# A change to a kernel

A Trainium2 kernel in raw Bass. Each change is traced through the code before it is run; then its result is given, and at the end why.

## The inputs

From the reference program:

~~~python
D_MODEL = 1024
BATCH = 1
SEQ = 512
DEPTH = 1
HEAD_DIM = 64
D_MIX = D_MODEL
A_HEADS = D_MIX // 2 // HEAD_DIM
A_KV = A_HEADS // 4
B_HEADS = D_MIX // 2 // HEAD_DIM
B_KV = B_HEADS // 4
D_A = A_HEADS * HEAD_DIM
D_B = B_HEADS * HEAD_DIM
KV_A = A_KV * HEAD_DIM
KV_B = B_KV * HEAD_DIM
N_HEADS_TOTAL = A_HEADS + B_HEADS
SWA_WINDOW = 128
ATTN_BLOCK = 128
CMP_LEN = 32
CMP_STRIDE = 16
CMP_HIDDEN = 256
SEL_LEN = 64
SEL_TOPK = 16
NSA_WINDOW = 512
NSA_Q_CHUNK = 32
N_NSA_BRANCHES = 3
N_BUCKETS = 32
MAX_DISTANCE = 128
FORCE_BONUS = 1e4
EPS = 1e-6
PROJ_SIZES = (D_A, KV_A, KV_A, D_A,
              D_B, KV_B, KV_B, KV_B, KV_B, KV_B, KV_B, D_B, B_HEADS * N_NSA_BRANCHES)
D_PROJ = sum(PROJ_SIZES)
DEPTH_2 = 2
GRID_W = 64
CTX_LEN = 256
N_MIXERS = 4
NORM_EPS = 1e-6
ROPE_THETA = 10000.0
BLOCK = 128
NEG_INF = -1e30
DIFF_HEADS = D_MODEL // (2 * HEAD_DIM)
DIFF_V_DIM = 2 * HEAD_DIM
DIFF_QK_WIDTH = 2 * DIFF_HEADS * HEAD_DIM
DIFF_V_WIDTH = DIFF_HEADS * DIFF_V_DIM
def setup_inputs(seed=0):
    out = dict(first_inputs(seed))
    for name, value in second_inputs(seed + 1).items():
        if name != "x":
            out[name + "_2"] = value
    return out
def setup_inputs(seed=0):
    import zlib
    import numpy as np
    out = dict(_drawn_inputs(seed))
    spreads = {}
    factors = {'b_ada': 8.0,
     'norm_gain': 5.069,
     'b_nsa_gate': 8.0,
     'q_gain_a': 8.0,
     'k_gain_a': 8.0,
     'sinks': 30.008,
     'q_gain_b': 8.0,
     'k_gain_cmp': 8.0,
     'k_gain_sel': 8.0,
     'k_gain_win': 8.0,
     'cmp_pos_k': 8.0,
     'w_cmp_k1': 4.762,
     'w_cmp_k2': 4.931,
     'rel_bias': 3.548,
     'diff_q_norm_2': 8.0,
     'diff_k_norm_2': 8.0,
     'diff_lam_q1_2': 64.0,
     'diff_lam_k1_2': 64.0,
     'diff_lam_q2_2': 8.0,
     'diff_lam_k2_2': 8.0,
     'diff_subln_2': 30.443,
     'norm2_2': 8.0}
    for name, (base, spread) in spreads.items():
        noise = np.random.default_rng([zlib.crc32(name.encode()), seed]).standard_normal(out[name].shape)
        drawn = base * np.exp(spread * noise) if base else spread * noise
        out[name] = jnp.asarray(drawn.astype(out[name].dtype))
    for name, factor in factors.items():
        out[name] = (out[name] * factor).astype(out[name].dtype)
    return out
~~~

## The kernel

This version passes the check below. Parts that the changes do not touch are left out, as marked.

~~~python
from contextlib import ExitStack
import numpy as np
import concourse.bass as bass
from concourse import mybir
F32 = mybir.dt.float32
F32R = mybir.dt.float32r
ALU = mybir.AluOpType
ACT = mybir.ActivationFunctionType
AX = mybir.AxisListType
P = 128
D = 1024
S = 512
CTX = 256
KEYS = S + CTX
KT = D // P
QT = S // P
HD = 64
FF = 2816
FT = FF // P
NC = (S - 32) // 16 + 1
NCP = 32
# ... lines 22 to 31 left out
V_ADAB, V_POSK, V_POSV = 128, 224, 240
C_ID, C_BLK, C_ONE, C_ROT, C_MASK, C_HOT, C_HEAD, C_COS, C_SIN = 0, 128, 256, 384, 512, 768, 1408, 1424, 1680
C_KEEP = 768
C_ALL = 1936
STAGES = [
    ("x_in", 1, 0, 8, 0, 0),
    ("mods1", 1, 0, 0, 4, 0),
    ("norm_a", 1, 0, 0, 1, 0),
    ("ada_a", 1, 0, 0, 1, 0),
    ("kcvc", 1, 2, 2, 0, 0),
    ("z", 1, 8, 8, 0, 0),
# ... lines 43 to 49 stand in the diff
    ("wo1", 1, 4, 0, 0, 0),
    ("wo2", 1, 4, 0, 0, 0),
    ("ada5", 1, 0, 0, 2, 0),
    ("norm_d", 1, 0, 0, 1, 0),
# ... lines 54 to 68 left out
def starts():
# ... lines 70 to 74 left out
    out["end"] = (g, t, u, n, 0, 0, 0, 0)
    return out
START = starts()
P_Z, P_DIFF, P_UP = START["z"][0], START["diff"][0], START["up0"][0]
# ... lines 79 to 116 left out
TILES = [(g, k, a) for g in range(GROUPS) for k, a in (NEXT_TILES if g else FIRST_TILES)]
# ... lines 118 to 125 left out
def used_by(p):
    b, at = divmod(p - P_DIFF, 2)
# ... lines 128 to 133 left out
def roped_before(n):
    return sum(TILES[m][1] != "V" and TILES[m][2] != 2 for m in range(n))
# ... lines 136 to 148 left out
def splits_at(t):
# ... lines 150 to 152 left out
    for b in range(2, 3 * GROUPS):
        first = min(n for n in range(len(TILES)) if block_of(n) == b - 1) if b > 2 else 2
        out += [2 * b + i for i in range(2) if first + i == t]
    return out
def heads_at(t):
    return {30: [0, 1], 31: [2, 3], 34: [4], 35: [5], 38: [6], STEPS - 1: [7]}.get(t, [])
ATT = [(j, qt, g, 0) for j in range(4) for qt in range(QT) for g in range(2)]
N_A = len(ATT)
ATT += [(4 + j, qt, g, x) for j in range(4) for qt in range(QT) for x in (1, 2) for g in range(2)]
# ... lines 162 to 172 stand in the diff
OUT_STEPS = (0, 1, 3, 4)
def fill_norm(i):
    return sum(FILLS[n][0] != "V" for n in range(i))
def keys_normed(pp):
    return max(2, FILLS.index(("Q", pp - 4)) - 2)
# ... lines 178 to 182 left out
A_SLOTS = 3
def sums_before(n):
    return sum(16 if p[3] else 8 for p in PARTS[:n])
def sums_done(i):
    n, k = divmod(i, KT)
    return sums_before(n) + (2 * k + 2 if PARTS[n][3] else k + 1)
class At:
    def __init__(self, stage, i=0):
        self.g0, self.t0, self.u0, self.n0, self.pg, self.pt, self.pu, self.pn = START[stage]
        self.i, self.stage = i, stage
    def first(self):
        return self.stage in AFTER_NORM and self.i == 0
    def panel(self, j):
        return self.g0 + j + self.pg * self.i
    def tile_round(self, t):
        return (self.t0 + t) // 2 + (self.pt // 2) * self.i
    def small(self, u):
        return self.u0 + u + self.pu * self.i
    def norm(self, n):
        return self.n0 + n + self.pn * self.i
def wait(eng, sem, value):
    if isinstance(value, int) and value <= 0:
        return
    eng.wait_ge(sem, value)
def hybrid_then_diff_conv(nc, ins, consts, dist_rows, dist_table, out):
    with ExitStack() as ctx:
        def sb(name, shape, dt=F32, stack=ctx):
            return stack.enter_context(nc.sbuf_tensor(name, shape, dt))
        def sem(name):
            return ctx.enter_context(nc.semaphore(name))
# ... lines 213 to 218 left out
        CN = sb("CN", [P, C_KEEP])
        VT = sb("VT", [P, 256])
        AW = sb("AW", [P, A_SLOTS, 1024])
        AA = sb("AA", [P, 2, 1024])
        SQ = sb("SQ", [P, 2, S])
        RAW = sb("RAW", [P, 2, S])
        LT = sb("LT", [P, S])
        RS = sb("RS", [P, 2, S])
        SS = sb("SS", [P, S])
        GN = sb("GN", [P, 8])
        CS = sb("CS", [P, 24])
        M1 = sb("M1", [P, 24])
        M2 = sb("M2", [P, 12 * 8])
        MC = sb("MC", [P, 2 * 8])
# ... lines 233 to 238 left out
        GD = sb("GD", [P, 2, HD])
        DS = sb("DS", [P, 116])
        IDENT, BLK, ONES, ROT = (CN[:, c:c + P] for c in (C_ID, C_BLK, C_ONE, C_ROT))
# ... lines 242 to 252 left out
        AC = sb("AC", [P, 1024], F32, one)
# ... lines 254 to 328 left out
        PS = ctx.enter_context(nc.psum_tensor("PS", [P, 8, S], F32))
        SMALL = 7
        SIDE = 1
# ... lines 332 to 340 left out
        tile_done = sem("tile_done")
        acc_free = [sem(f"acc_free{b}") for b in range(2)]
        small_done, small_free = sem("small_done"), sem("small_free")
        sq_ready, raw_ready, rs_ready, nrm_out = sem("sq_ready"), sem("raw_ready"), sem("rs_ready"), sem("nrm_out")
# ... lines 345 to 351 stand in the diff
            "hid_act", "hid_turned", "hid_in", "cmp_k", "cmp_v", "cmp_raw", "cmp_ln", "cmp_sum", "vc_in"))
        dist_out = sem("dist_out")
        h_sq, ss_zero, ss_add = sem("h_sq"), sem("ss_zero"), sem("ss_add")
        ln_rs, ln_scale, ln_t, ln_hi, ln_lo = (sem(n) for n in ("ln_rs", "ln_scale", "ln_t", "ln_hi", "ln_lo"))
# ... lines 356 to 410 left out
        def tile_ready(eng, n):
            if last_of_block(n):
                eng.wait_ge(w_used, used_by(P_DIFF + 2 * block_of(n) + 1))
            else:
                eng.wait_ge(t_done, sum(not last_of_block(m) for m in range(n + 1)))
# ... lines 416 to 420 left out
        def tile_turned(eng, n):
            eng.wait_ge(x_done, TURNS.index(("T", n)) + 1)
        DS_MAX, DS_DEN, DS_DEN1, DS_REC, DS_COEF, DS_OSS, DS_OREC, DS_OT = 0, 8, 16, 18, 20, 24, 32, 40
        DS_OV, DS_ORS, DS_OSC, DS_SS, DS_RS, DS_LN, DS_OLN = 48, 56, 64, 72, 88, 104, 112
        def small(c, n=1):
            return DS[:, c:c + n]
# ... lines 427 to 444 left out
        def wait_accs(eng, stage):
            a = At(stage)
            for t in range(2):
                eng.wait_ge(acc_free[(a.t0 + t) % 2], a.tile_round(t))
# ... lines 449 to 472 left out
        def rows_in(eng, share):
            for v, src in small_rows()[share::2]:
# ... lines 475 to 479 left out
                eng.dma_start(dst, src).then_inc(vec_in, 16)
        @block.sync
        def _(sp):
# ... lines 483 to 491 left out
            def panel(a, j, src, kts=8, cols=P):
                s = a.panel(j) % 2
                wait(sp, w_lo, 2 * (a.panel(j) - 1))
                sp.dma_start(WS[:, s, 0:kts, 0:cols], src).then_inc(w_loaded[s], 16)
# ... lines 496 to 503 left out
            def hidden_in(q):
                w = ins[("w_cmp_k1", "w_cmp_v1")[q // 4]][0][4 * P * (q % 4):4 * P * (q % 4 + 1), :]
                wait(sp, m_lo, q)
                sp.dma_start(MW[:, :, :], w.rearrange("(k p) n -> p k n", p=P)).then_inc(m_loaded, 16)
            def head_pair(a, j, c):
                p = a.panel(j)
                wait(sp, w_lo, 2 * (p - 1))
# ... lines 511 to 538 left out
            for half in range(2):
                for c in range(4):
                    p = At("att").panel(8 + c) if half == 0 else At("w_out2").panel(c)
                    wait(sp, w_lo, 2 * (p - 1))
# ... lines 543 to 547 left out
            def staged(p, *parts):
                wait(sp, w_lo, 2 * (p - 1))
                stage = WS[:, p % 2, :, :].rearrange("p a b -> p (a b)").rearrange("p (k c) -> p k c", k=4)
                for c, n, src in parts:
                    sp.dma_start(stage[:, :, c:c + n], src).then_inc(w_loaded[p % 2], 16)
# ... lines 553 to 592 left out
        def _(pool):
# ... lines 594 to 598 left out
            pool.wait_ge(small_free, At("ada_a").small(0) + 1)
# ... lines 600 to 604 left out
            def load_part(i):
                n, k = divmod(i, KT)
                name, layer, q, _ = PARTS[n]
                if i >= A_SLOTS:
                    pool.wait_ge(part_sum, sums_done(i - A_SLOTS))
                w = ins[name][layer].rearrange("(k p) n -> k p n", p=P)
                pool.dma_start(AW[:, i % A_SLOTS, :], w[k, :, q * D:(q + 1) * D]).then_inc(part_in[i % A_SLOTS], 16)
# ... lines 612 to 619 left out
        def _(pe):
# ... lines 621 to 624 left out
            def take_acc(a, t):
                b = (a.t0 + t) % 2
                second = a.stage in ("up0", "up1") and a.i == 1 or a.stage == "conv_in" and a.i == 0 and 2 <= t < 4
                wait(pe, acc_free[b], a.tile_round(t) - (1 if second else 0))
# ... lines 629 to 631 left out
            def take_small(a, u):
                wait(pe, small_free, a.small(u))
                return small_bank(a)
# ... lines 635 to 668 left out
            def turn_in(a, t, src, n):
                b = take_acc(a, t)
                for tt in range(n):
                    m = tp(PS[:, b, tt * P:(tt + 1) * P], src[:, tt, t * P:(t + 1) * P], IDENT)
                m.then_inc(tile_done, 1)
            def add_up(a, u, sums):
                bank = take_small(a, u)
                for f in range(KT):
                    m = mm(bank[:, f:f + 1], sums[:, f * P:(f + 1) * P], ONES[:, 0:1], start=True, stop=True)
                m.then_inc(small_done, 1)
                return m
# ... lines 680 to 688 stand in the diff
                    m = mm(PS[:, bank, f:f + 1], AA[:, n % 2, f * P:(f + 1) * P], ONES[:, 0:1], start=True, stop=True)
                m.then_inc(small_done, 1)
            def square_sum(stage, count, beside=0):
                a = At(stage)
                pe.wait_ge(ss_add, count - 1)
                wait(pe, small_free, a.small(0) - beside)
                mm(PS[:, SMALL, :], ONES, SS[:, :], start=True, stop=True).then_inc(small_done, 1)
            def head_sum(a, u, n, cols=S, of=None):
                pe.wait_ge(sq_ready, a.norm(n) + 1)
                bank = take_small(a, u)
                mm(bank[:, 0:cols], BLK if of is None else of, SQ[:, (a.n0 + n) % 2, 0:cols],
                   start=True, stop=True).then_inc(small_done, 1)
# ... lines 701 to 703 left out
            for k in range(2):
                take_small(a, k)
                tp(PS[:, SMALL, 0:P], VEC[:, k, :], IDENT).then_inc(small_done, 1)
            pe.wait_ge(row_in, 48)
            for k in range(2):
                take_small(a, 2 + k)
                mm(PS[0:16, SMALL, 0:320], RB[:, :], HOT[:, k * 320:(k + 1) * 320], start=True, stop=True)\
                    .then_inc(small_done, 1)
            pe.wait_ge(x_in, 16)
            sums = At("norm_a")
            take_small(sums, 0)
            def add_square(f):
                pe.wait_ge(h_sq, f + 1)
                m = mm(PS[:, SMALL, :], ONES, SQ[:, f % 2, :], start=(f == 0), stop=(f == KT - 1))
                m.then_inc(ss_add if f < KT - 1 else small_done, 1)
# ... lines 719 to 730 left out
            m.then_inc(small_done, 1)
# ... lines 732 to 779 left out
            def turn_values(a, u):
# ... lines 781 to 783 left out
                m.then_inc(small_done, 1)
# ... lines 785 to 807 left out
            def att_small(name):
                return ATT_SMALLS.index(name)
# ... lines 810 to 829 left out
            def weigh(v):
# ... lines 831 to 833 left out
                if v == 0:
                    pe.wait_ge(small_free, att.small(0))
                elif v < N_A and v % 8 == 0:
                    pe.wait_ge(o_out, v // 8)
                elif v >= N_A and (v - N_A) % 4 == 0:
                    pe.wait_ge(o_out, 4 + (v - N_A) // 4)
                if v == N_A:
                    pe.wait_ge(small_free, att.small(att_small("f4")) + 1)
# ... lines 842 to 847 left out
            def turn_pair(pp):
                pe.wait_ge(o_out, pp + 1 if pp < 4 else 4 + 4 * (pp - 3))
                bank = take_small(att, att_small(f"y{pp}"))
                for qt in range(QT):
                    m = tp(bank[:, qt * P:(qt + 1) * P], ON[:, qt, :], IDENT)
                m.then_inc(small_done, 1)
            def compressed_logits(j):
                pe.wait_ge(nrm_out, att.norm(fill_norm(FILLS.index(("Q", j)))) + 1)
                bank = take_small(att, att_small(f"l{j}"))
# ... lines 857 to 859 left out
                m.then_inc(small_done, 1)
            def compressed_turn(j):
                pe.wait_ge(c_exp, j + 1)
                bank = take_small(att, att_small(f"t{j}"))
                for qt in range(QT):
                    m = tp(bank[0:2 * NCP, qt * P:(qt + 1) * P], CE[:, 2 * qt:2 * qt + 2, :].rearrange("p g n -> p (g n)"), IDENT)
                m.then_inc(small_done, 1)
            def compressed_weigh(j):
                if j == 0:
                    pe.wait_ge(cpt_zero, 1)
                bank = take_small(att, att_small(f"w{j}"))
                both = VCP[:, :, :].rearrange("p g d -> p (g d)")
                for qt in range(QT):
                    m = mm(bank[:, qt * P:(qt + 1) * P], CPT[:, qt * P:(qt + 1) * P], both, start=True, stop=True)
# ... lines 874 to 890 stand in the diff
                elif kind == "f" and FILLS[int(j)][0] == "V":
                    pe.wait_ge(fill_free, int(j) + 1)
                    turn_values(att, att_small(name))
                elif kind == "f":
                    head_sum(att, att_small(name), fill_norm(int(j)))
                elif kind == "y":
                    turn_pair(int(j))
                elif kind == "l":
                    compressed_logits(int(j))
                elif kind == "t":
                    compressed_turn(int(j))
                elif kind == "w":
# ... lines 903 to 908 stand in the diff
                for t in range(2):
                    for tt, x in enumerate((RAW, RS)):
                        flat, f = x[:, :, :].rearrange("p a n -> p (a n)"), 2 * q + t
                        m = tp(bank[:, t * CTX + tt * P:t * CTX + (tt + 1) * P], flat[:, f * P:(f + 1) * P], IDENT)
                m.then_inc(small_done, 1)
            def fill_panel(v):
# ... lines 915 to 917 left out
                if v % 4 == 0:
                    take_panel(att, f)
                    wait(pe, fill_free, f)
# ... lines 921 to 937 left out
            def fill_out(v):
                t, o = divmod(v - OUT_AT, 7)
# ... lines 940 to 945 left out
                m = mix_rows(0, p, t, [OUT_STEPS.index(o)])
# ... lines 947 to 955 left out
            for v in range(N_ATT):
                turn(v)
                if v % 2 and v + 3 < N_ATT:
                    logits(v + 3)
                    logits(v + 4)
                if 0 < v < N_A:
                    fill_panel(v)
                if OUT_AT <= v:
# ... lines 964 to 971 stand in the diff
            def out_part(t, ks):
                p = At("w_out2").panel(t // 2)
                pe.wait_ge(w_lo, 2 * (p + 1))
                if ks[0] == 4:
                    if t == 0:
                        pe.wait_ge(fill_free, 16)
                    elif t >= 6:
# ... lines 979 to 1020 left out
            def turn(what):
# ... lines 1022 to 1031 left out
                for j in range(4):
                    if kind == "O":
                        src = SS[:, j * P:(j + 1) * P]
                    else:
                        c = 2 * P * (j % 2) + P * (j // 2)
                        src = RS[:, turned_before(n) % 2, c:c + P]
# ... lines 1038 to 1041 left out
            def diff_logits(u):
                g, e, qt = parts_of(u)
                if u == 0:
                    for n in range(1, 8):
                        tile_taken(pe, n)
                    pe.wait_ge(x_free, TURNS.index(("T", last_turned(0))) + 1)
                else:
                    pe.wait_ge(d_exp, 2 * u)
                if u and u % 8 == 0:
                    pe.wait_ge(x_free, TURNS.index(("T", last_turned(g))) + 1)
# ... lines 1052 to 1067 left out
            def diff_weigh(u):
# ... lines 1069 to 1072 left out
                if u % 4 == 0:
                    wait(pe, o_taken, u // 4)
# ... lines 1075 to 1140 left out
            for x in range(2):
                pe.wait_ge(wo_res, 8 + WO2_BANK.index(SUM_BANKS[x]) + 1)
# ... lines 1143 to 1193 left out
        def _(act):
# ... lines 1195 to 1214 left out
            def squares(a, t, count, src):
                act.wait_ge(acc_free[acc(a, t)], a.tile_round(t) + 1)
                act.wait_ge(ss_add, count - 2)
                f(SQ[:, t % 2, :], src, ACT.Square).then_inc(h_sq, 1)
            def root(a, u, out_ap, scale, done, cols):
                act.wait_ge(small_done, a.small(u) + 1)
                f(LT[:, 0:cols], PS[:, SIDE if a.stage == "att" else SMALL, 0:cols], ACT.Ln, bias=EPSC[:, 0:1], scale=scale).then_inc(small_free, 1)
                act.wait_ge(small_free, a.small(u) + 1)
# ... lines 1223 to 1226 left out
            def head_square(a, n, src, cols=S):
                f(SQ[:, (a.n0 + n) % 2, 0:cols], src, ACT.Square).then_inc(sq_ready, 1)
            def head_root(a, u, n, cols=S, width=HD):
                wait_norm(act, a, n)
                wait(act, rs_ready, a.norm(n))
# ... lines 1232 to 1248 left out
            for which, name in enumerate(("diff_q_norm_2", "diff_k_norm_2")):
                for half in range(2):
                    src, dst = ins[name][0], GD[:, which, 32 * half:32 * half + 32]
# ... lines 1252 to 1374 left out
            def split_tile(t):
                act.wait_ge(small_free, att.small(ATT_SMALLS.index(f"y{t}")) + 1)
# ... lines 1377 to 1385 left out
            def att_small_taken(name):
# ... lines 1387 to 1392 left out
                elif kind == "c":
                    q = int(j)
                    act.wait_ge(ctx_t, q + 1)
                    act.wait_ge(small_free, att.small(u) + 1)
                    f(CAH[:, 2 * q:2 * q + 2, :].rearrange("p t n -> p (t n)"), LT[:, :], ACT.Copy).then_inc(ctx_hi, 1)
                elif kind == "t":
                    act.wait_ge(small_done, att.small(u) + 1)
                    f(CPT[0:2 * NCP, :], PS[0:2 * NCP, SIDE, :], ACT.Copy).then_inc(small_free, 1)
                elif name == "lam":
                    act.wait_ge(small_done, att.small(u) + 1)
                    f(SM[:, 62:64], PS[:, SIDE, 0:2], ACT.Exp).then_inc(small_free, 1)
            def context_square(t):
                act.wait_ge(ctx_in, 32)
                flat = (RAW, RS)[t][:, :, :].rearrange("p a n -> p (a n)")
                wait(act, ctx_sq, t)
# ... lines 1408 to 1459 left out
            def residual_square(t):
                act.wait_ge(out_res, t + 1)
                wait(act, ss_add, 6 + t)
# ... lines 1463 to 1487 left out
            def norm_half(h):
                for k in range(KT):
                    act.wait_ge(ln_t, 8 + 8 * h + k + 1)
                    f(A2H[:, k, CTX * h:CTX * (h + 1)], RAW[:, k % 2, 0:CTX], ACT.Identity, bias=M2[:, k:k + 1]).then_inc(ln_hi, 1)
                    if h == 0 and k == 3:
                        tile_square(0)
            def tile_square(n):
# ... lines 1495 to 1502 left out
                wait(act, t_sum, turned_before(n))
# ... lines 1504 to 1514 left out
            def take_turned(what):
                act.wait_ge(x_done, TURNS.index(what) + 1)
# ... lines 1517 to 1543 left out
            def take_weighted(u):
                act.wait_ge(d_pt, u + 1)
                wait(act, d_pv, u)
                f(PDT[:, :], FLAT[:, 5 * S:5 * S + KEYS], ACT.Copy).then_inc(d_pto, 1)
            def split_head(hd):
                if hd < 4:
                    tile_ready(act, TILES.index((3, "V", 2)))
                else:
                    act.wait_ge(w_used, At("wo1").g0)
                act.wait_ge(x_free, TURNS.index(("O", hd)) + 1)
# ... lines 1554 to 1615 left out
            for a, _ in passes(act, "conv_in"):
                for j in range(2):
# ... lines 1618 to 1621 left out
                    if not (a.first() and j == 0):
# ... lines 1623 to 1629 left out
        def _(dve):
            tt, ts, stt, copy = dve.tensor_tensor, dve.tensor_scalar, dve.scalar_tensor_tensor, dve.tensor_copy
# ... lines 1632 to 1643 left out
            def add_squares(t, count):
                dve.wait_ge(h_sq, count + 1)
                wait(dve, ss_add, count - 1)
                tt(SS[:, :], SS[:, :], SQ[:, t % 2, :], ALU.add).then_inc(ss_add, 1)
# ... lines 1648 to 1654 stand in the diff
                    before, src = sums_before(n), AW[:, i % A_SLOTS, :]
                    sums, c = AA[:, n % 2, :], (0 if name == "w_ada" else 8) + k
                    step = 2 if with_context else 1
                    dve.wait_ge(part_in[i % A_SLOTS], 16 * (i // A_SLOTS + 1))
                    if k == 0:
                        wait(dve, part_read, n - 1)
                        ts(sums, src, CS[:, c:c + 1], None, ALU.mult).then_inc(part_sum, 1)
# ... lines 1662 to 1673 stand in the diff
                dve.wait_ge(small_done, a.small(u) + 1)
# ... lines 1675 to 1680 stand in the diff
                    dve.wait_ge(ada_loaded[k], 16)
                    if k == 0:
                        m = ts(both, AB[:, k, :], CS[:, k:k + 1], None, ALU.mult)
                        m.then_inc(ada_used, 1)
                    else:
                        dve.wait_ge(ada_used, 2 * k - 1)
                        for half in range(2):
                            c = slice(D * half, D * (half + 1))
                            stt(both[:, c], AB[:, k, c], CS[:, k:k + 1], both[:, c], ALU.mult, ALU.add)\
                                .then_inc(ada_used, 1)
            def layer_norm(L, R, src, hi, lo, tok, scale, shift, gain, rs, n=S, tiles=range(KT)):
                if R is not None:
                    stt(NS[:, :], scale, 1.0, VT[:, gain:gain + 8], ALU.add, ALU.mult).then_inc(ln_scale, 1)
                    dve.wait_ge(ln_scale, R + 1)
                    dve.wait_ge(ln_rs, R + 1)
                def low(k):
                    dve.wait_ge(ln_hi, 8 * L + k + 1)
                    stt(lo[:, k, tok], RAW[:, k % 2, 0:n], shift[:, k:k + 1], hi[:, k, tok].bitcast(F32),
                        ALU.add, ALU.subtract).then_inc(ln_lo, 1)
                for k in tiles:
                    if k >= 2:
                        dve.wait_ge(ln_lo, 8 * L + k - 1)
                    stt(RAW[:, k % 2, 0:n], src[:, k, tok], NS[:, k:k + 1], RS[:, rs, tok], ALU.mult, ALU.mult)\
# ... lines 1704 to 1707 left out
            def take_raw(a, n, src, gain, done, cols=S):
# ... lines 1709 to 1711 left out
                ts(RAW[:, (a.n0 + n) % 2, 0:cols], src, gain, None, ALU.mult).then_inc(done, 1)
# ... lines 1713 to 1719 left out
            for k in range(2):
                dve.wait_ge(small_done, a.small(k) + 1)
                copy(VT[:, k * P:(k + 1) * P], PS[:, SMALL, 0:P]).then_inc(small_free, 1)
            for k in range(2):
                dve.wait_ge(small_done, a.small(2 + k) + 1)
                copy(US[:, k * 320:(k + 1) * 320], PS[0:16, SMALL, 0:320]).then_inc(small_free, 1)
            dve.wait_ge(small_free, a.small(0) + 1)
            for q, (v, factor) in enumerate(((V_QA, 0.125), (V_QB, 0.125), (V_DQ, 0.125), (V_SUB, 1.0 - LAM_INIT))):
                ts(GN[:, q:q + 1], VT[:, v:v + 1], factor, None, ALU.mult).then_inc(gains, 1)
# ... lines 1729 to 1735 left out
            dve.wait_ge(small_done, At("ada_a").small(0) + 1)
            tt(M1[:, 0:16], PS[:, SMALL, 0:16], VT[:, V_BADA:V_BADA + 16], ALU.add).then_inc(small_free, 1)
            dve.wait_ge(small_free, At("ada_a").small(0) + 1)
# ... lines 1739 to 1747 left out
            def add_position(kv):
                dve.wait_ge(t2_in[kv], 64)
                for g in range(2):
                    t2 = T2[:, kv, g, :]
                    src = bass.AP(t2.tensor, t2.offset, [t2.ap[0], [2, 16], [16, NC]])
                    pos = VT[:, V_POSK + 16 * kv:V_POSK + 16 * kv + 16].rearrange("p (m o) -> p m o", o=1)
                    tt(XB[:, kv, :, g, :], src, pos.to_broadcast([P, 16, NC]), ALU.add).then_inc(xb_add, 1)
# ... lines 1755 to 1790 left out
            tt(GT[:, :, :], PS[:, 4, 0:QT * NGATE].rearrange("p (t n) -> p t n", t=QT),
               GBB[:, :].rearrange("p (o n) -> p o n", o=1).to_broadcast([P, QT, NGATE]), ALU.add).then_inc(gate_in, 1)
# ... lines 1793 to 1796 left out
            ts(GT[:, :, :], GT[:, :, :], 1.0, None, ALU.add).then_inc(gate_add, 1)
# ... lines 1798 to 1804 left out
            for j in range(1, 4):
                split(a, 3 + j)
                add_pieces(12 + j, 13 + j)
                if j == 2:
                    dve.wait_ge(cmp_sq, 1)
                    ts(CQ[:, 1, :], PS[:, 6, 0:2 * NC], VT[:, V_KCMP:V_KCMP + 1], None, ALU.mult).then_inc(cmp_raw, 1)
# ... lines 1811 to 1825 left out
            def biased(v):
# ... lines 1827 to 1835 left out
                if x == 0:
                    c0, c1, o = 2 * P - n, 2 * P + 1, n + 1
                    table = TBA[:, pp + 4 * g, c0:c1]
                else:
                    c0, c1, o = 0, n, n
                    table = TBB[:, pp % 2, g, S - n:S]
                dve.tensor_tensor_reduce(ZP[:, v % 4, 0:o], PS[:, ROW + v % ROWS, c0:c1], table, -1.0, 3e38,
                                         ALU.add, ALU.min, SM[:, 4 + v % 4:5 + v % 4]).then_inc(z_max, 1)
# ... lines 1844 to 1847 left out
            def pair_scaled(pp):
                dve.wait_ge(pv_done, 8 * pp + 8)
                dve.wait_ge(o_weight, pp + 1)
                if pp:
                    dve.wait_ge(small_done, att.small(ATT_SMALLS.index(f"y{pp - 1}")) + 1)
                tt(view(ON[:, 0, :], [HD, 8], [1, HD]), view(PS[:, OB, :], [HD, 8], [1, HD]),
                   view(SM[:, 24:32], [1, 8], [0, HD]), ALU.mult).then_inc(o_out, 1)
            def group_weights(n):
                dve.wait_ge(p_exp, N_A + 4 * n + 4)
# ... lines 1857 to 1861 left out
            def group_mixed(n):
                pp, qt, _, _ = ATT[N_A + 4 * n]
                dve.wait_ge(pv_done, N_A + 4 * n + 4)
                dve.wait_ge(o_weight, 4 + 2 * n + 2)
                if qt == 0:
                    dve.wait_ge(c_keep, pp - 3)
                    dve.wait_ge(small_done, att.small(ATT_SMALLS.index(f"y{pp - 1}")) + 1)
                for g in range(2):
                    stt(ON[:, qt, HD * g:HD * (g + 1)], PS[:, OB, HD * g:HD * (g + 1)], SM[:, 36 + g:37 + g], OC[:, qt, g, :],
                        ALU.mult, ALU.add).then_inc(o_first, 1)
# ... lines 1872 to 1876 left out
            def take_pair(pp):
                dve.wait_ge(small_done, att.small(ATT_SMALLS.index(f"y{pp}")) + 1)
                tt(Y[:, pp, :], PS[:, SIDE, :], Y[:, pp, :], ALU.mult).then_inc(small_free, 1)
# ... lines 1880 to 1884 left out
            def compressed_maxima(j):
                u, c = att.small(ATT_SMALLS.index(f"l{j}")), 7 * j
                flat = CE[:, :, :].rearrange("p a n -> p (a n)")
                dve.wait_ge(small_done, u + 1)
                tt(flat, PS[:, SIDE, 0:8 * NCP], CN[:, C_MASK:C_MASK + 8 * NCP], ALU.add).then_inc(small_free, 1)
                dve.wait_ge(small_free, u + 1)
                dve.tensor_reduce(SC[:, 0:8], CE[:, :, :], AX.X, ALU.max).then_inc(c_step, 1)
                dve.wait_ge(c_step, c + 1)
                ts(SC[:, 8:16], SC[:, 0:8], FLOOR, None, ALU.max).then_inc(c_step, 1)
                dve.wait_ge(c_step, c + 2)
                tt(CE[:, :, :], CE[:, :, :], wide(SC[:, 8:16]), ALU.subtract).then_inc(c_step, 1)
            def compressed_weights(j):
                c = 7 * j
                dve.wait_ge(c_exp, j + 1)
                dve.tensor_reduce(SC[:, 16:24], CE[:, :, :], AX.X, ALU.add).then_inc(c_step, 1)
                dve.wait_ge(c_step, c + 4)
                ts(SC[:, 24:32], SC[:, 16:24], 1e-30, None, ALU.max).then_inc(c_step, 1)
# ... lines 1902 to 1907 left out
            def compressed_kept(j):
                dve.wait_ge(c_step, 7 * j + 7)
                dve.wait_ge(small_done, att.small(ATT_SMALLS.index(f"w{j}")) + 1)
                for g in range(2):
                    m = tt(OC[:, :, g, :], view(PS[:, SIDE, HD * g:], [P, QT], [1, HD]),
                           view(SC[:, 40 + g:], [2, QT], [0, HD]), ALU.mult)
                    m.then_inc(small_free if g else c_keep, 1)
            def fill_raw(i):
                n = fill_norm(i)
                kind, c = FILLS[i]
                gain = qb if kind == "Q" else VT[:, V_KSEL + c - 1:V_KSEL + c]
                take_raw(att, n, PS[:, 0, :], gain, fill_free)
            def fill_normed(i):
                kind, c = FILLS[i]
                norm(att, fill_norm(i), QB_T[:, c, :] if kind == "Q" else KN[:, c, :], (fill_free, i + 1))
# ... lines 1923 to 1937 stand in the diff
                    tt(GN[:, 5:6], SM[:, 63:64], SM[:, 62:63], ALU.subtract).then_inc(lam_out, 1)
                    dve.wait_ge(lam_out, 1)
                    ts(GN[:, G_LAM:G_LAM + 1], GN[:, 5:6], LAM_INIT, None, ALU.subtract).then_inc(lam_out, 1)
                elif kind == "l":
                    compressed_maxima(int(j))
                elif kind == "w":
                    compressed_kept(int(j))
                elif kind == "y":
                    take_pair(int(j))
                elif kind == "c":
                    take_context(int(j))
# ... lines 1949 to 1956 stand in the diff
                dve.wait_ge(small_done, u + 1)
                for t in range(2):
                    k = 2 * q + t
                    ts(LT[:, CTX * t:CTX * (t + 1)], PS[:, SIDE, CTX * t:CTX * (t + 1)], NS[:, k:k + 1], MC[:, k:k + 1],
                       ALU.mult, ALU.add).then_inc(small_free if t else ctx_t, 1)
# ... lines 1962 to 1965 left out
            def first_residual(t):
# ... lines 1967 to 1970 left out
                stt(H[:, t, :], PS[:, 0, :], M1[:, 16 + t:17 + t], H[:, t, :], ALU.mult, ALU.add).then_inc(fill_free, 1)
# ... lines 1972 to 1976 left out
            for v in range(N_ATT):
                if v + 2 < N_ATT:
# ... lines 1979 to 1981 left out
                if v and v <= N_A and v % 8 == 0:
                    pair_weights(v // 8 - 1)
                    pair_scaled(v // 8 - 1)
                if v > N_A and v % 4 == 0:
                    group_weights((v - N_A) // 4 - 1)
                    group_mixed((v - N_A) // 4 - 1)
                for name in ATT_SMALLS:
                    if SMALL_AT[name] == v - (2 if name[0] == "w" or name == "lam" else 1):
                        att_small_taken(name)
                    if name[0] == "l" and name != "lam" and SMALL_AT[name] == v - 3:
                        compressed_weights(int(name[1:]))
                    if name[0] == "c" and SMALL_AT[name] == v - 2:
                        split_context(int(name[1:]))
                i = (v - 6) // 4
                if v % 4 == 2 and 0 <= i < 8 and FILLS[i][0] != "V":
                    fill_normed(i)
# ... lines 1998 to 2004 stand in the diff
                    split(att, 9 + (36, 56, 70, 84).index(v))
                if v in SPLIT_AT:
                    split_tile(SPLIT_AT.index(v))
                if v > OUT_AT and (v - OUT_AT) % 7 == OUT_STEPS[-1] + 1:
                    first_residual((v - OUT_AT) // 7)
                if v < N_A and v % 4 == 3 and FILLS[v // 4][0] != "V":
# ... lines 2011 to 2019 left out
            def residual_tile(a, t, per, r, gate, more=True, squared=True):
# ... lines 2021 to 2027 left out
                stt(h, PS[:, b, :], by, h, ALU.mult, ALU.add).then_inc(acc_free[b], 1)
# ... lines 2029 to 2039 left out
            def take_layer_part(stage, u, n, bank=None):
# ... lines 2041 to 2043 left out
                dve.wait_ge(small_done, At(stage).small(u) + 1)
                c = 8 * (n - 1)
                tt(M2[:, c:c + 8], PS[:, bank, 0:8], VT[:, V_ADAB + c:V_ADAB + c + 8], ALU.add).then_inc(part_read, 1)
                dve.wait_ge(part_read, n + 1)
                dve.memset(MARK[:, 0:1], 0.0).then_inc(small_free, 1)
            def rope_tables():
                dve.wait_ge(rope_in, 32)
                ts(GD[:, 0, :], GD[:, 0, :], 0.125, None, ALU.mult).then_inc(tables, 1)
# ... lines 2052 to 2094 left out
            def tile_sum(n):
# ... lines 2096 to 2099 left out
                dve.tensor_reduce(small(DS_SS + 8 * (c % 2), 8), SQ[:, 0, :].rearrange("p (h d) -> p h d", d=HD), AX.X,
                                  ALU.add).then_inc(t_sum, 1)
# ... lines 2102 to 2109 left out
            def tile_rope(n):
# ... lines 2111 to 2124 left out
                xm, t1, rot = RAW[:, 0, :], RAW[:, 1, :], LT[:, :]
# ... lines 2126 to 2141 left out
            def mixed(u):
# ... lines 2143 to 2148 left out
                stt(E[:, 0, :], E[:, 1, :], small(DS_COEF + u % 2), E[:, 0, :], ALU.mult, ALU.add).then_inc(d_out, 1)
# ... lines 2150 to 2157 left out
            def out_scale(hd):
# ... lines 2159 to 2162 left out
                if hd:
                    dve.wait_ge(x_done, TURNS.index(("O", hd - 1)) + 1)
# ... lines 2165 to 2169 left out
            def out_residual(t, half, bank):
                if t % 2:
                    dve.wait_ge(w_used, At("wo1").g0 + 4 * half + t // 2 + 1)
# ... lines 2173 to 2176 left out
                stt(H[:, t, :], PS[:, bank, :], M2[:, 16 + t:17 + t], H[:, t, :], ALU.mult, ALU.add).then_inc(wo_res, 1)
# ... lines 2178 to 2268 left out
            for a, _ in passes(dve, "conv_in"):
                for j in range(2):
# ... lines 2271 to 2278 left out
                    for tap in range(3):
                        wt = VT[:, bass.ds(2 * a.i + (V_CONV + 8 * tap + j), 1)]
                        if tap == 0:
                            ts(CV[:, j, :], CU[:, j, 0:S], wt, None, ALU.mult).then_inc(c_tap, 1)
# ... lines 2283 to 2297 left out
def constants():
# ... lines 2299 to 2305 left out
    end = np.arange(NCP)[None, None, :] * 16 + 31
# ... lines 2307 to 2321 left out
    for tile in range(QT):
        for half in range(2):
            for pair in range(2):
                at = P * (tile // 2) + HD * half + 32 * (tile % 2) + 16 * pair
# ... lines 2326 to 2336 left out
def kernel(**inputs):
# ... lines 2338 to 2341 left out
    for name in _INS:
        a = np.ascontiguousarray(inputs[name])
        arrays[f"in_{name}"] = a
        ins[name] = nc.dram_tensor(f"in_{name}", a.shape, mybir.dt.from_np(a.dtype), kind="ExternalInput").ap()
# ... lines 2346 to 2353 left out
~~~

## The check

Each version is built for the chip and then run in the instruction-level simulator with its race detector on. The run must end, and the outputs must be finite and agree with the reference within bounds. A version can fail by a data race, a semaphore race, a deadlock, NaN or inf, wrong values, a read of memory that it has not written, or a refusal by the build. The simulator fills memory that was never written with NaN and refuses most reads of bytes that still belong to an earlier tile.

## Change 1, to the kernel above

~~~diff
--- before.py
+++ after.py
@@ -43,7 +43,7 @@
     ("ada_gate", 1, 0, 0, 1, 0),
     ("gate", 1, 1, 1, 0, 0),
     ("kvq", 1, 6, 6, 6, 5),
-    ("att", 1, 12, 0, 38, 6),
+    ("att", 1, 12, 0, 36, 6),
     ("w_out2", 1, 4, 0, 0, 0),
     ("norm_b", 1, 0, 0, 1, 0),
     ("diff", 1, 24, 0, 0, 0),
@@ -162,11 +162,11 @@
 N_ATT = len(ATT)
 FILLS = [("Q", 0), ("K", 1), ("V", 1), ("K", 2), ("V", 2), ("Q", 1), ("Q", 2), ("Q", 3)]
 SMALL_AT = {f"f{i}": 4 * i + 4 for i in range(8)}
-SMALL_AT.update({"e0": 1, "e1": 2, "y0": 11, "y1": 19, "l0": 22, "t0": 25, "y2": 27, "w0": 33, "y3": 35, "g0": 37, "g1": 41, "c0": 54, "c1": 63, "c2": 66, "c3": 86})
-for _j in range(1, 4):
-    _b = N_A + 16 * _j
-    SMALL_AT.update({f"l{_j}": _b - 8, f"t{_j}": _b - 5, f"w{_j}": _b, f"y{3 + _j}": _b + 3})
-SMALL_AT.update({"h0": 70, "lam": 74, "y7": N_ATT})
+SMALL_AT.update({"e": 3, "y0": 10, "l0": 14, "y1": 18, "t0": 22, "y2": 26, "w0": 30, "y3": 35})
+SMALL_AT.update({"l1": 40, "t1": 43, "g": 47, "w1": 49, "y4": 52, "c0": 54})
+SMALL_AT.update({"l2": 56, "t2": 59, "c1": 61, "w2": 64, "y5": 67, "c2": 69})
+SMALL_AT.update({"l3": 72, "t3": 75, "h": 78, "w3": 80, "y6": 83, "c3": 86, "lam": 89, "y7": N_ATT})
+SUMS_AT = {"e": (1, True, {0: 4, 1: 4, 2: 4, 3: 4}), "g": (2, True, {44: 4, 45: 4, 46: 4, 47: 4}), "h": (3, False, {76: 3, 77: 3, 78: 2})}
 ATT_SMALLS = sorted(SMALL_AT, key=lambda name: SMALL_AT[name])
 SPLIT_AT = [36, 37, 38, 39, 53, 69, 85]
 OUT_AT = 40
@@ -345,7 +345,7 @@
         ada_loaded = [sem(f"ada_loaded{k}") for k in range(KT)]
         ada_used = sem("ada_used")
         part_in = [sem(f"part_in{s}") for s in range(A_SLOTS)]
-        part_sum, part_read, part_cread = sem("part_sum"), sem("part_read"), sem("part_cread")
+        part_sum, part_read = sem("part_sum"), sem("part_read")
         cs_ready, gains, rows_out, table_in = sem("cs_ready"), sem("gains"), sem("rows_out"), sem("table_in")
         m_loaded, m_hi, m_lo, m_used = (sem(n) for n in ("m_loaded", "m_hi", "m_lo", "m_used"))
         hid_act, hid_turned, hid_in, cmp_k, cmp_v, cmp_raw, cmp_ln, cmp_sum, vc_in = (sem(n) for n in (
@@ -680,9 +680,6 @@
             def add_part(a, u, n):
                 pe.wait_ge(part_sum, sums_before(n + 1))
                 add_up(a, u, AA[:, n % 2, :])
-            def add_context(a, u, n):
-                pe.wait_ge(part_sum, sums_before(n + 1))
-                add_up(a, u, AC[:, :])
             def add_beside(a, u, n, bank):
                 pe.wait_ge(part_sum, sums_before(n + 1))
                 for f in range(KT):
@@ -874,17 +871,7 @@
                 m.then_inc(small_done, 1)
             def att_small_work(name):
                 kind, j = name[0], name[1:]
-                if name == "e0":
-                    add_part(att, att_small("e0"), 1)
-                elif name == "e1":
-                    add_context(att, att_small("e1"), 1)
-                elif name == "g0":
-                    add_part(att, att_small("g0"), 2)
-                elif name == "g1":
-                    add_context(att, att_small("g1"), 2)
-                elif name == "h0":
-                    add_part(att, att_small("h0"), 3)
-                elif name == "lam":
+                if name == "lam":
                     pe.wait_ge(lam_mul, 2)
                     bank = take_small(att, att_small("lam"))
                     mm(bank[:, 0:2], ONES, SM[:, 60:62], start=True, stop=True).then_inc(small_done, 1)
@@ -903,6 +890,20 @@
                     compressed_weigh(int(j))
                 elif kind == "c":
                     turn_context(int(j))
+            def att_sums(v):
+                for name, (n, with_context, groups) in SUMS_AT.items():
+                    if v not in groups:
+                        continue
+                    first = sum(groups[w] for w in groups if w < v)
+                    if first == 0:
+                        pe.wait_ge(part_sum, sums_before(n + 1))
+                        take_small(att, att_small(name))
+                    for f in range(first, first + groups[v]):
+                        sums = AC[:, :] if f >= KT else AA[:, n % 2, :]
+                        at = f % KT * P
+                        m = mm(PS[:, SIDE, f:f + 1], sums[:, at:at + P], ONES[:, 0:1], start=True, stop=True)
+                    if v == max(groups):
+                        m.then_inc(small_done, 1)
             def turn_context(q):
                 pe.wait_ge(ctx_out, 2)
                 bank = take_small(att, att_small(f"c{q}"))
@@ -964,8 +965,9 @@
                     fill_out(v)
                 if v:
                     weigh(v - 1)
+                att_sums(v)
                 for name in ATT_SMALLS:
-                    if SMALL_AT[name] == v:
+                    if SMALL_AT[name] == v and name not in SUMS_AT:
                         att_small_work(name)
             weigh(N_ATT - 1)
             turn_pair(7)
@@ -1648,7 +1650,7 @@
             def clear_squares(k):
                 dve.memset(SS[:, :], 0.0).then_inc(ss_zero, 1)
                 dve.wait_ge(ss_zero, k - 1)
-            def add_pieces(first, end):
+            def add_pieces(first, end, later=False):
                 for i in range(first, end):
                     n, k = divmod(i, KT)
                     name, _, _, with_context = PARTS[n]
@@ -1662,12 +1664,18 @@
                     else:
                         dve.wait_ge(part_sum, before + step * (k - 1) + 1)
                         stt(sums, src, CS[:, c:c + 1], sums, ALU.mult, ALU.add).then_inc(part_sum, 1)
-                    if with_context and k == 0:
-                        wait(dve, part_cread, n - 1)
-                        ts(AC[:, :], src, CS[:, 16:17], None, ALU.mult).then_inc(part_sum, 1)
-                    elif with_context:
-                        dve.wait_ge(part_sum, before + 2 * k)
-                        stt(AC[:, :], src, CS[:, 16 + k:17 + k], AC[:, :], ALU.mult, ALU.add).then_inc(part_sum, 1)
+                    if with_context and not later:
+                        add_context_piece(i)
+            def add_context_piece(i):
+                n, k = divmod(i, KT)
+                src = AW[:, i % A_SLOTS, :]
+                if k == 0:
+                    if n == 2:
+                        dve.wait_ge(small_free, At("att").small(ATT_SMALLS.index("e")) + 1)
+                    ts(AC[:, :], src, CS[:, 16:17], None, ALU.mult).then_inc(part_sum, 1)
+                else:
+                    dve.wait_ge(part_sum, sums_before(n) + 2 * k)
+                    stt(AC[:, :], src, CS[:, 16 + k:17 + k], AC[:, :], ALU.mult, ALU.add).then_inc(part_sum, 1)
             def take_part(a, u, v, dst, at, read):
                 def cut(x, c, n):
                     return x[:, c:c + n] if isinstance(c, int) else x[:, bass.ds(c, n)]
@@ -1675,6 +1683,10 @@
                 bank = PS[:, SIDE if a.stage == "att" else SMALL, :]
                 tt(cut(dst, at, 4), bank[:, 0:4], cut(VT, v, 4), ALU.add).then_inc(read, 1)
                 tt(cut(dst, at + 4, 4), bank[:, 4:8], cut(VT, v + 4, 4), ALU.add).then_inc(small_free, 1)
+            def take_both(u, v, at):
+                dve.wait_ge(small_done, u + 1)
+                tt(M2[:, at:at + 8], PS[:, SIDE, 0:8], VT[:, v:v + 8], ALU.add).then_inc(part_read, 1)
+                tt(MC[:, at:at + 8], PS[:, SIDE, 8:16], VT[:, v:v + 8], ALU.add).then_inc(small_free, 1)
             def add_ada():
                 both = AA[:, :, :].rearrange("p a n -> p (a n)")
                 for k in range(KT):
@@ -1923,15 +1935,11 @@
             def att_small_taken(name):
                 kind, j = name[0], name[1:]
                 u = ATT_SMALLS.index(name)
-                if name == "e0":
-                    take_part(att, u, V_ADAB, M2, 0, part_read)
-                elif name == "e1":
-                    take_part(att, u, V_ADAB, MC, 0, part_cread)
-                elif name == "g0":
-                    take_part(att, u, V_ADAB + 8, M2, 8, part_read)
-                elif name == "g1":
-                    take_part(att, u, V_ADAB + 8, MC, 8, part_cread)
-                elif name == "h0":
+                if name == "e":
+                    take_both(u, V_ADAB, 0)
+                elif name == "g":
+                    take_both(u, V_ADAB + 8, 8)
+                elif name == "h":
                     take_part(att, u, V_ADAB + 16, M2, 16, part_read)
                 elif name == "lam":
                     dve.wait_ge(small_free, att.small(u) + 1)
@@ -1949,8 +1957,7 @@
             def take_context(q):
                 u = att.small(ATT_SMALLS.index(f"c{q}"))
                 if q == 0:
-                    dve.wait_ge(part_cread, 2)
-                    dve.wait_ge(small_free, att.small(ATT_SMALLS.index("g1")) + 1)
+                    dve.wait_ge(small_free, att.small(ATT_SMALLS.index("g")) + 1)
                     stt(NS[:, :], MC[:, 8:16], 1.0, VT[:, V_N1:V_N1 + 8], ALU.add, ALU.mult).then_inc(ctx_scale, 1)
                     dve.wait_ge(ctx_scale, 1)
                 wait(dve, ctx_lo, q)
@@ -1998,7 +2005,9 @@
                 if v % 4 == 1 and v < N_A:
                     split(att, v // 4 + 1)
                 if 4 <= v <= 32 and v % 4 == 0:
-                    add_pieces(16 + (v - 4) // 4, 17 + (v - 4) // 4)
+                    add_pieces(16 + (v - 4) // 4, 17 + (v - 4) // 4, True)
+                if 6 <= v <= 34 and v % 4 == 2:
+                    add_context_piece(16 + (v - 6) // 4)
                 if 38 <= v <= 66 and v % 4 == 2:
                     add_pieces(24 + (v - 38) // 4, 25 + (v - 38) // 4)
                 if v in (36, 56, 70, 84):
~~~

### Trace

1. Hunks in order.
- STAGES "att": smalls per pass 38 becomes 36.
- SMALL_AT: e0/e1, g0/g1, h0 become e, g, h; many slots move; SUMS_AT is new.
- Semaphore `part_cread` is removed.
- PE: `add_context` is removed; `att_small_work` loses five names; `att_sums(v)` is new and writes PS[:, SIDE, 0:16] from AA/AC.
- PE loop: calls `att_sums(v)` before the named smalls.
- DVE: `add_pieces` gets `later`; `add_context_piece` writes AC.
- DVE: `take_both` is new (M2, MC, `part_read`, `small_free`).
- DVE: `att_small_taken` and `take_context` follow the new names.
- DVE loop: context pieces come at v = 6..34, two steps after the main pieces.

2. Count of smalls. New names: f0..f7 8; e, y0, l0, y1, t0, y2, w0, y3 8; l1, t1, g, w1, y4, c0 6; l2, t2, c1, w2, y5, c2 6; l3, t3, h, w3, y6, c3, lam, y7 8. The total is 36. Old: 8 + 14 + 12 + 3 = 37 by names: e0, e1, y0, y1, l0, t0, y2, w0, y3, g0, g1, c0..c3 is 15, then 12 for j = 1..3, then 3; 8 + 15 + 12 + 3 = 38. Both constants match their dicts, so `small(u)` of later stages stays in step.

3. Are slots distinct? The f slots are 4, 8, ..., 32. Others: 3, 10, 14, 18, 22, 26, 30, 35, 40, 43, 47, 49, 52, 54, 56, 59, 61, 64, 67, 69, 72, 75, 78, 80, 83, 86, 89, N_ATT. N_A = 4·4·2 = 32, and the second part is 4·4·2·2 = 64, so N_ATT = 96. No two coincide. Order: e(3), f0(4), f1(8), y0(10), f2(12), l0(14), f3(16), y1(18), f4(20), t0(22), f5(24), y2(26), f6(28), w0(30), f7(32), y3(35), l1...

4. SIDE bank sharing through the spread sums. `take_small` is called at the first group only: e at v = 0, g at 44, h at 76. Between first and last group no other small may use the bank: e spans 0..3, none before; g spans 44..47, l1 at 40, t1 at 43, w1 at 49; h spans 76..78, t3 at 75, w3 at 80. No named small falls within. `take_small(att, att_small("e"))` waits `small_free` ≥ att.small(0), so the preceding stage's smalls are drained. For g, t1 must be taken: t1 is read by ACT, and the wait covers it. Each group writes distinct columns f, each start=True. The first_mm clears bits, not data, as the Trainium skill's PSUM page states, and nothing accumulates across columns. Data survives.

5. Column counts. e: 4+4+4+4 = 16; g: 16; h: 3+3+2 = 8. For f < 8 sums are AA[:, n % 2], for f ≥ 8 AC at (f % 8)·128. `take_both` reads 0:8 into M2 and 8:16 into MC. The old h used 0:8, and `take_part` reads 0:4 and 4:8. Good. Does PE compute `att_sums(0)` early? It waits `part_sum ≥ sums_before(2)`, that is parts 0 and 1.

6. Does part 1 complete before v = 0? Pieces 8..15: the DVE runs `add_pieces(12 + j, 13 + j)` for j = 1..3 before the attention loop, giving 13, 14, 15, with `later` False. So both sums of part 1 are complete before the DVE's loop. PARTS is left out, but pieces 16.. being n = 2 with context matches the code. The PE wait at v = 0 needs only earlier DVE work.

7. Is AA/AC overwritten while e's matmuls read? AA for n = 2 is slot 0; e reads AA slot 1. For piece 16 at v = 4, `wait(dve, part_read, n - 1)` is part_read ≥ 1. Part 0 is not in attention; its increment source is ada. The old code's first attention `part_read` increment was `take_part(... M2, 0, part_read)` for n = 1, and `take_layer_part` waits part_read ≥ n + 1 after its own. With n = 3: e gives 1, g 2, h 3, then take_layer_part at n = 4 waits 5?? That printed wait follows its increment: 3 + 1 + ... = 4 for n = 4, needing n + 1 = 5. So a count of 1 comes from part 0 or from two increments... `take_part` gives one each. Hence part 0 increments `part_read` once (in left-out lines), and the total after e is 2, unchanged from the old code. So part_read ≥ 1 at n = 2 only means part 0 was read, which protects AA slot 0. Part 3 (AA slot 1) waits part_read ≥ 2, meaning e taken. Good.

8. AC for n = 2, k = 0 waits `small_free ≥ att.small(index e) + 1`. index e is 0. `take_both`'s last increment on small_free gives that, and it follows small_done of the last e matmul. Piece 16's context part comes at v = 6; `att_small_taken("e")` is called on DVE when SMALL_AT − 1... the code reads `SMALL_AT[name] == v - 1`, so e at DVE v = 4, earlier than 6. No cycle there. But small_free is shared by engines: can another small's increment meet the wait? Each small's taker follows small_done in order and PE takes small u only after free u, so value u + 1 means small u freed.

9. `part_sum` counting with split pieces. Old order per piece: main at before + 2k + 1, context at before + 2k + 2. New order on DVE: at v = 4 main piece 16, v = 6 context 16, v = 8 main 17, v = 10 context 17. Main and context still alternate, and the last is v = 32 (piece 23), v = 34 (context 23). Piece 24 at v = 38 comes after. `stt` main k waits before + 2(k−1) + 1, that is the previous main; context k waits sums_before(n) + 2k, that is the previous context's increment. All increments are from one engine. Is the increment order certain? VectorE is strict FIFO, so it is as before.

10. AW slot reuse. load_part(i) waits `sums_done(i − 3)` = before + 2k + 2, which includes the context read. `add_context_piece` reads AW[:, i % 3] without waiting part_in; main piece i on the same DVE waited for it. Does Pool's prefetch deadlock? Piece i+3 loads after context i; main i+1 at v = 8 needs piece 17, loaded after context 14. Fine.

11. The g sum: PE at v = 44 waits sums_before(3). Context 23 comes at DVE v = 34. Can DVE reach 34 before PE reaches 44? DVE needs PE logits a few steps ahead only. No cycle. g taken at DVE v = 48. AA slot 1 for piece 24 at DVE v = 38 waits part_read ≥ 2: e taken. Part 3 finishes at v = 66 (piece 31); h at PE 76. Part 4 (AA slot 0) waits part_read ≥ 3, g. PE h reads AA slot 1. Fine.

12. e on the PE at v = 0..3 and DVE piece 16's context wait: DVE v = 6 comes after take at v = 4. PE's f0 at v = 4 does `take_small` waiting e free, which DVE does at its v = 4, after `biased` work for v + 2 = 6. Does biased(6) need PE logits 6? PE issues logits v + 3 and v + 4 at odd v: at v = 3 logits 6 and 7, before `att_sums(3)`. So logits 6 are issued. `turn(3)` at PE needs DVE/ACT work of earlier v. f0 is a "Q" head_sum needing sq_ready, from head_square on ACT at v = 3. Fine; the old slot for f0 was also 4.

13. Takes by DVE of new slots. "y" taken at slot + 1; y0 at PE 10: `turn_pair(0)` waits `o_out ≥ 1`; DVE's pair_scaled(0) runs at v = 8. DVE order: pair_scaled(1) at v = 16 waits y0 done (PE 10). y1 at PE 18, o_out 2 from DVE 16. y2 at 26, DVE 24. y3 at 35, o_out 4 from DVE 32. y4: o_out ≥ 8, group_mixed(3) at DVE v = 48; PE y4 at 52. y5: 12, DVE 64; PE 67. y6: 16, DVE 80; PE 83. Is PE far ahead? At PE v = 67, weigh(66) needs probabilities; (66 − 32) % 4 = 2, fine.

14. group_mixed with qt 0: n = 0 at DVE v = 36, pp = 4: waits `c_keep ≥ 1` and small_done of y3 (PE 35). c_keep 1 comes from compressed_kept(0), w0 at PE 30, DVE at slot + 2 = 32. Good. n = 4 at DVE v = 52: pp = 5 waits c_keep ≥ 2 and y4 done. w1 at PE 49, DVE 51. y4 at PE 52. At DVE 52 waiting y4 needs PE to reach 52's small work: PE 52 first does turn(52), weigh(51), possibly logits. turn(52) needs exp of 52, and biased(52) was at DVE v = 50. weigh(52) at PE 53 waits o_out from group_mixed(4), (52 − 32) % 4 = 0, after y4. Good. n = 8 at DVE 68: y5 at PE 67, w2 64 → DVE 66. n = 12 at DVE 84: y6 at PE 83, w3 80 → DVE 82.

15. OC overwrite: compressed_kept(1) at DVE 51 writes OC while group_mixed(3) at DVE 48 read it; is group 3 the last of pp 4? Yes. Old w1 was at _b = 48, DVE 50. Similarly kept(2) at 66 after group at 64; kept(3) at 82 after 80. For w0, first use is at 36. Same-engine order: the write is issued after the read.

16. Compressed chain: compressed_logits(0) waits nrm_out for ("Q",0), fill 0, normed at DVE v = 6; l0 at PE 14. compressed_maxima at DVE 15, compressed_weights at `v - 3` = 17; t0 at PE 22 waits c_exp (ACT). CE: l1 maxima at DVE 41 overwrites CE after t0 turned and w0. KC operand exists from an earlier stage, so l0 earlier is fine if its inputs are not produced in attention: old l0 at 22 waited for Q0 only. CPT needs `cpt_zero` at w0 alone; t0 writes by ACT at 23, w0 at 30. VCP is filled in left-out lines. For j: l1 Q1 fill 5, normed at DVE 26; l2 Q2 fill 6 at 30; l3 Q3 at 34. Fine.

17. c's: take_context(0) waits g's small_free, and c0 at PE 54 is after g 47. `small_free` ≥ g + 1 covers both take_both writes? The MC write carries the increment and MC is what NS reads. Good. M2's write carries part_read; M2 gate use later follows part_read. turn_context(q) reads RAW/RS: c1 moved 63 → 61, c2 66 → 69. RAW and RS hold ctx until c3 (86 unchanged). take_context writes LT; ACT copies LT to CAH; `root` also writes LT, but in attention its last use is for f7, slot 32. `wait(dve, ctx_lo, q)` guards LT: split_context(q−1) runs at slot + 2 = 63 for c1, before take_context(2) at 70. c0: take at 55, split at 56. c1: take 62. Ordered.

18. lam at 89: work waits lam_mul ≥ 2, ACT exp of SM[:, 62:64] waits small_done; DVE taken at 91. Its ACT schedule of `att_small_taken` lies in left-out lines. GN lam is used in diff. SM 60:62 written earlier than 74, so later is safe; 62:64 not otherwise touched in printed lines.

19. Hidden users of slot numbers: ACT lines 1377-1392 and its loop, split_tile(t) waiting y{t} with SPLIT_AT [36, 37, 38, 39, 53, 69, 85]. y3 at PE 35, DVE take 36; y4 52, taken DVE 53; y5 67, 68; y6 83, 84: all at or before the split. In the DVE loop att_small_taken precedes `if v in SPLIT_AT`. y3 taken at 36, split_tile(0) at 36: fine. OUT_AT 40 fill_out uses y0..y3. The ACT loop's root for f uses SIDE, unchanged.

20. h: PE 76..78, DVE taken 79. w3 at 80 waits h free. c_exp for t3 at 75: l3 72, DVE maxima 73, weights 75 waits c_exp. t3's bank is copied by ACT; h's take_small at PE 76 waits ACT's copy. ACT at its v ≈ 76 may wait on exp of later blocks whose logits PE issued: logits to 79 or so. No printed cycle. Bank conflict: while h's matmuls write SIDE, no reader of SIDE is live because free was waited. `m.then_inc` on the last matmul covers earlier ones since matmuls complete in order.

21. AC as stack `one`: AC lives in a nested stack; context work ends DVE 34 and PE 47, where previously 41, so any later write to its bytes must follow that. Its region is not shown; a tensor that aliases AC is likely written after `att`, since PE's old read at 41 was in the same loop.

22. Weighing. Slots, counts, alternation of part_sum, and the AA, AC and AW guards all close. The riskiest new access is `ts(AC[:, :], src, CS[:, 16:17], ...)` for part 2 over AC that e's matmuls read at v = 2..3; it is closed by `dve.wait_ge(small_free, At("att").small(ATT_SMALLS.index("e")) + 1)`. The remaining risk is a stall in the left-out ACT loop with the moved slots. The forecast is a pass.

Verdict before the run: it passes the check (chance of passing: 77 in 100).

### Result

The version failed with a data race.

~~~text
PsumBankConflict: PSUM bank conflict (core 0): DVE READ(PS) and the earlier PE WRITE(PS) both use PSUM bank 1, partitions 0-31, and nothing orders them: the earlier instruction is PE instruction #654 and engine DVE is only synchronized with PE instructions through #647.
Prior Instruction I-1651 :  PE Matmult out=[dt.float32@PS_set+527:[[4096, 128], [1, 1]]] in=[dt.float32@CN_set+256:[[768, 128], [1, 1]], dt.float32@AC_set+896:[[1024, 128], [1, 128]]] start_tensor_calc=True stop_tensor_calc=True tile_size=(128, 128) tile_position=(0, 0)  update:S[small_done]++1
Current Instruction I-13583 : DVE TensorTensor wait:S[small_done]>=1 out=[dt.float32@M2_set:[[96, 128], [1, 8]]] in=[dt.float32@PS_set+512:[[4096, 128], [1, 8]], dt.float32@VT_set+128:[[256, 128], [1, 8]]] op=AluOpType.add  update:S[part_read]++1
~~~

## Trying a fix

The message sets the DVE read of PS+512, bank 1 (`SIDE`), against PE #654, which writes PS+527 from AC+896: column 15, the last `e` matmul. DVE is synchronized only through PE #647, and its own wait is `small_done` >= 1. The change's `take_both` waits for `u + 1`, but `att_small_taken` passes `u = ATT_SMALLS.index(name)`, which is 0 for `e`. Smalls of earlier stages have long met that count. `take_part` adds the stage's start through `a.small(u)`. `g` has index 18, so its wait for 19 also omits the start. The repair must supply the absolute count. Doing so inside `take_both` mends both callers; `compressed_maxima` and `take_context` already convert `u` before their waits.

~~~diff
--- before.py
+++ after.py
@@ -1685,5 +1685,5 @@
                 tt(cut(dst, at + 4, 4), bank[:, 4:8], cut(VT, v + 4, 4), ALU.add).then_inc(small_free, 1)
             def take_both(u, v, at):
-                dve.wait_ge(small_done, u + 1)
+                dve.wait_ge(small_done, At("att").small(u) + 1)
                 tt(M2[:, at:at + 8], PS[:, SIDE, 0:8], VT[:, v:v + 8], ALU.add).then_inc(part_read, 1)
                 tt(MC[:, at:at + 8], PS[:, SIDE, 8:16], VT[:, v:v + 8], ALU.add).then_inc(small_free, 1)
~~~

The increment on the last of the sixteen matmuls now precedes both reads, and so the `part_read` and `small_free` increments that protect AA and AC. `e` finishes on PE at v = 3 and is taken on DVE at v = 4; `g` finishes at 47 and is taken at 48, so the true wait adds no printed cycle. No count or space changes. The remaining risk is a later fault from moved slots, likely in the left-out ACT loop or compressed-key inputs. Chance of passing: 77 in 100.

The patched version passed the check.

The run confirms that the absolute count closes the reported conflict and that no fault hid behind it in the check; the patched version was not run on a chip. The patch cures the fault and gives up no part of the change. One edit serves `e` and `g`, but no run tested `g` alone. The left-out ACT loop and compressed-key inputs, named as a likely risk in the forecast, raised no fault. The printed code shows no other raw `ATT_SMALLS` index used as a wait value.

## Why change 1 failed

The printed stages before "att" hold 4 + 1 + 1 + 1 + 6 = 13 smalls, so with counts that start at zero `e` needs `small_done` ≥ 14 and `g`, at index 18, needs 32. Before the change every sum of ada parts in "att" went through `take_part`, whose `a.small(u) + 1` carried that base.

The deciding rule is on the Trainium skill's PSUM page: a TensorE write and a VectorE read of one bank and quadrant at once raise `PSUM_COLLISION`, and the reader mostly gets wrong data. A chip has no such order either, so it can be harmed.

The trace in hindsight. Step 5 read only the columns of `take_both` and never quoted its wait, though the diff prints `dve.wait_ge(small_done, u + 1)` just above the reads. Step 8 then assumed that the last increment of `take_both` "follows small_done of the last e matmul". Working out the value for `e` and setting it beside the one that `take_part` would give shows 1 against 14.

The sentence of step 8 that each small's taker follows `small_done` is false for `e` too. Other closings rest on the same assumption and fail as argued for the failing version. Step 7's "e taken" at `part_read` ≥ 2 holds only if the take waits for the sums. Step 11 repeats it for `e` and extends it to `g`. Step 17 is right that the `small_free` of `g` covers both writes of `take_both`, but the wait for 19 rather than 32 does not itself order them after the sums. Step 22 names the AC overwrite as closed by a `small_free` wait whose increment comes unguarded. In the patched version these closings regain their ground. Step 20's claim about `h` holds in both versions, since `h` still goes through `take_part`.

Step 15's conclusion about OC holds, and for `compressed_kept(1)` the code orders it by waits, not by issue order alone: `weigh(48)` waits for `o_out` ≥ 8 before w1, and `compressed_kept(1)` waits for the `small_done` of w1. That `group_mixed` raises `o_out` after its reads of OC rests on left-out lines.

To carry over. When a change replaces a helper that took the stage and added its base to a semaphore index, compute the new helper's wait value in numbers for its first call and compare it with the producer's count.
